# A change to a kernel

A Trainium2 kernel in Tile. Each change is traced through the code before it is run; then its result is given, and at the end why.

## The inputs

From the reference program:

~~~python
D_MODEL = 1024
BATCH = 1
SEQ = 256
DEPTH = 1
CHUNK = 64
Q_BLOCK = 128
EPS = 1e-6
ROPE_THETA = 10000.0
DA_HEADS = 4
DA_HEAD_DIM = 64
DA_V_DIM = 2 * DA_HEAD_DIM
DA_QK_WIDTH = DA_HEADS * 2 * DA_HEAD_DIM
DA_WIDTH = DA_HEADS * DA_V_DIM
HG_HEADS = 4
HG_KEY_DIM = 128
HG_V_DIM = 128
HG_WIDTH = HG_HEADS * HG_KEY_DIM
N_BRANCHES = 2
IN_SPLITS = [DA_QK_WIDTH, DA_QK_WIDTH, DA_WIDTH,
             HG_WIDTH, HG_WIDTH, HG_HEADS * HG_V_DIM, HG_HEADS * HG_V_DIM,
             D_MODEL, D_MODEL]
IN_COLS = sum(IN_SPLITS)
N_EXPERTS = 32
TOP_K = 4
D_EXPERT = D_MODEL
SWIGLU_LIMIT = 7.0
SWIGLU_ALPHA = 1.702
MOE_BLOCK = 256
kernel_name = "hybrid_diffattn_hgrn2_moe_block"
_drawn_inputs = setup_inputs
def setup_inputs(seed: int = 0) -> dict:
    key = jax.random.key(seed)
    ks = jax.random.split(key, 32)
    nrm = lambda k, shape, s: jax.random.normal(k, shape, jnp.float32) * s
    gain = lambda k, shape: 1.0 + 0.05 * jax.random.normal(k, shape, jnp.float32)
    L, D, E = DEPTH, D_MODEL, N_EXPERTS
    return {
        "x": nrm(ks[0], (BATCH, SEQ, D), 1.0),
        "c": nrm(ks[1], (BATCH, D), 1.0),
        "w_mod": nrm(ks[2], (L, D, 6 * D), 0.5 * D ** -0.5),
        "b_mod": nrm(ks[3], (L, 6 * D), 0.02),
        "norm_pre_mix": gain(ks[4], (L, D)),
        "norm_post_mix": gain(ks[5], (L, D)),
        "w_in": nrm(ks[6], (L, D, IN_COLS), D ** -0.5),
        "da_lambda_q1": nrm(ks[7], (L, DA_HEAD_DIM), 0.1),
        "da_lambda_k1": nrm(ks[8], (L, DA_HEAD_DIM), 0.1),
        "da_lambda_q2": nrm(ks[9], (L, DA_HEAD_DIM), 0.1),
        "da_lambda_k2": nrm(ks[10], (L, DA_HEAD_DIM), 0.1),
        "da_subln": gain(ks[11], (L, DA_V_DIM)),
        "hg_lb_logits": nrm(ks[12], (L + 1, HG_WIDTH), 0.1),
        "hg_norm": gain(ks[13], (L, HG_V_DIM)),
        "w_branch_a": nrm(ks[14], (L, DA_WIDTH, D), DA_WIDTH ** -0.5),
        "w_branch_b": nrm(ks[15], (L, HG_HEADS * HG_V_DIM, D), (HG_HEADS * HG_V_DIM) ** -0.5),
        "w_out": nrm(ks[16], (L, D, D), D ** -0.5),
        "norm_pre_ffn": gain(ks[17], (L, D)),
        "norm_post_ffn": gain(ks[18], (L, D)),
        "router_w": nrm(ks[19], (L, D, E), D ** -0.5),
        "router_b": nrm(ks[20], (L, E), 0.01),
        "w_gate_up": nrm(ks[21], (L, E, D, 2 * D_EXPERT), D ** -0.5),
        "b_gate_up": nrm(ks[22], (L, E, 2 * D_EXPERT), 0.02),
        "w_down": nrm(ks[23], (L, E, D_EXPERT, D), D_EXPERT ** -0.5),
        "b_down": nrm(ks[24], (L, E, D), 0.02),
    }
def setup_inputs(seed=0):
    import zlib
    import numpy as np
    out = dict(_drawn_inputs(seed))
    spreads = {}
    factors = {'da_lambda_q1': 2.699,
     'da_lambda_k1': 3.796,
     'da_lambda_q2': 8.0,
     'da_lambda_k2': 7.882,
     'hg_lb_logits': 5.893,
     'norm_post_ffn': 3.997,
     'router_b': 3.634,
     'b_gate_up': 8.0,
     'b_down': 8.0}
    for name, (base, spread) in spreads.items():
        noise = np.random.default_rng([zlib.crc32(name.encode()), seed]).standard_normal(out[name].shape)
        drawn = base * np.exp(spread * noise) if base else spread * noise
        out[name] = __import__('jax').numpy.asarray(drawn.astype(out[name].dtype))
    for name, factor in factors.items():
        out[name] = (out[name] * factor).astype(out[name].dtype)
    return out
~~~

## The kernel

This version passes the check below. Parts that the changes do not touch are left out, as marked.

~~~python
import math
from collections import deque
from contextlib import ExitStack
import numpy as np
import concourse.bass as bass
import concourse.tile as tile
from concourse import mybir
from concourse.masks import make_identity
from concourse._compat import with_exitstack
F32 = mybir.dt.float32
F32R = mybir.dt.float32r
BF16 = mybir.dt.bfloat16
# ... lines 13 to 17 left out
PSUM = bass.MemoryType.PSUM
P = 128
D = 1024
S = 256
KD = D // P
NT = S // P
NE = 32
TOPK = 4
DFF = 1024
H = 4
# ... lines 28 to 31 left out
CH = 64
C = 64
CA = 96
KI = 2
# ... lines 36 to 41 stand in the diff
    nc = tc.nc
    dump = dump or (lambda n, t: None)
    const = ctx.enter_context(tc.tile_pool(name="const", bufs=1, side="left"))
    arena = ctx.enter_context(tc.tile_pool(name="arena", bufs=1, side="left"))
    small = ctx.enter_context(tc.tile_pool(name="small", bufs=4, side="left"))
    lctx = ExitStack()
    late = lctx.enter_context(tc.tile_pool(name="late", bufs=1, side="right"))
    psa = ctx.enter_context(tc.tile_pool(name="psa", bufs=4, space=PSUM))
    psb = ctx.enter_context(tc.tile_pool(name="psb", bufs=2, space=PSUM))
    psc = ctx.enter_context(tc.tile_pool(name="psc", bufs=2, space=PSUM))
    def bank(pool, *shape):
        t = pool.tile([P, 512], F32, name="bank")
        if not shape:
            return t
# ... lines 56 to 62 stand in the diff
            held[i] = piece(i)
        return held[i]
    slots = deque()
    def use(*pieces):
        slots.clear()
        slots.extend(pieces)
    def chunk(src, *shape):
        i = slots.popleft()
        slots.append(i)
        v = part(piece(i), 0, *shape)
        nc.sync.dma_start(v, src)
        return v
    def part(t, off, *shape):
        t = ar(t) if isinstance(t, int) else t
        v = t[:, off : off + int(np.prod(shape))]
        if len(shape) == 2:
            return v.rearrange("p (a b) -> p a b", b=shape[1])
        if len(shape) == 3:
            return v.rearrange("p (a b c) -> p a b c", b=shape[1], c=shape[2])
        return v
    parts = deque((11, 12, 13))
    def split(v, n, m):
        hi = late.tile([P, 2048], F32R, name="hi", bufs=3).rearrange("p (a b) -> p a b", b=m)
        nc.scalar.copy(hi, v)
        lo = piece(parts[0], F32R).rearrange("p (a b) -> p a b", b=m)
        parts.rotate(-1)
# ... lines 89 to 96 left out
    as_rows = lambda ap: ap.rearrange("(r q) -> r q", q=P)
    one_row = lambda ap: ap.rearrange("(o q) -> o q", o=1)
    crow = late.tile([KD, P], F32, name="crow")
    nc.sync.dma_start(crow, as_rows(a["c"]))
    x = const.tile([P, NT, D], F32, name="x")
    nc.sync.dma_start(x, a["x"].rearrange("(t p) d -> p t d", p=P))
    vec = late.tile([P, P], F32, name="vec")
    nc.vector.memset(vec, 0.0)
    nc.scalar.dma_start(vec[32:48], as_rows(a["b_mod"][0 : 2 * D]))
    nc.scalar.dma_start(vec[0:8], as_rows(a["norm_pre_mix"]))
    nc.scalar.dma_start(vec[8:16], as_rows(a["norm_pre_ffn"]))
# ... lines 108 to 139 stand in the diff
    def rot(n, *shape):
        t, off, size, bufs = {"t0": (4, 0, 512, 2), "t1": (4, 1024, 512, 2), "t2": (5, 0, 512, 2), "at": (5, 1024, 256, 2)}[n]
        turn[n] = (turn.get(n, -1) + 1) % bufs
        return part(t, off + size * turn[n], *shape)
    def rstd_of(ss, n, dim):
        v = small.tile([P, 8], F32, name="rs_v")[:, :n]
        r = small.tile([P, 8], F32, name="rs_r")[:, :n]
        nc.vector.tensor_scalar(v, ss, 1.0 / dim, EPS, ALU.mult, ALU.add)
        nc.gpsimd.tensor_tensor(r, v, mhalf[:, :n], ALU.pow)
# ... lines 149 to 164 stand in the diff
    rx = rstd_of(ssx, NT, D)
    for t in range(NT):
        nc.vector.tensor_scalar(xn2[:, t], x[:, t], rx[:, t : t + 1], None, ALU.mult)
    sh1, sc1 = modc[:, 0:8], modc[:, 8:16]
    def mod_loads(h):
        ws = []
        for i in range(KD // 2):
            w = part(piece(slots.popleft()), 0, 2, 2, 512)
# ... lines 173 to 176 left out
    def mod_half(h, ws):
        pm = bank(psb)
        for i, w in enumerate(ws):
            for j in range(4):
                nc.tensor.matmul(pm[32 * j : 32 * j + 32], csx[:, 2 * i + j % 2], w[:, j // 2, j % 2], start=i == 0, stop=i == KD // 2 - 1)
        m = late.tile([P, 512], F32, name="modrow")
        nc.scalar.copy(m, pm)
        ptm = bank(psb, 4, P)
        for i in range(4):
            nc.tensor.transpose(ptm[:, i], m[:, i * P : (i + 1) * P], ident)
        src = ptm.rearrange("p i (m k r) -> p k m i r", m=2, k=2)[..., 0]
        of_half = lambda v: v.rearrange("p (m k) -> p m k", m=2)[:, :, 4 * h : 4 * h + 4]
        nc.vector.tensor_tensor(of_half(modc[:, 0:16]), src[:, 0], of_half(cols[:, 32:48]), ALU.add)
        nc.vector.tensor_tensor(of_half(modc[:, 0:16]), of_half(modc[:, 0:16]), src[:, 1], ALU.add)
        ks = slice(4 * h, 4 * h + 4)
        nc.vector.scalar_tensor_tensor(sa1[:, ks], sc1[:, ks], 1.0, npm[:, ks], ALU.add, ALU.mult)
    def transposed_cols(src, kp, pool):
        ph = bank(pool, 2, S)
        for k in range(2):
            for t in range(NT):
                nc.tensor.transpose(ph[:, k, t * P : (t + 1) * P], src[:, t, (2 * kp + k) * P : (2 * kp + k + 1) * P], ident)
        return ph
    hTh, hTl = (part(piece(i, F32R), 0, KD, S) for i in (14, 15))
    def normed(kp):
        ph = transposed_cols(xn2, kp, psc)
        f = late.tile([P, 512], F32, name="f", bufs=2).rearrange("p (k s) -> p k s", k=2)
        for i in range(2):
            ki = slice(2 * kp + i, 2 * kp + i + 1)
            nc.scalar.activation(hTh[:, 2 * kp + i], ph[:, i], AF.Identity, bias=sh1[:, ki], scale=sa1[:, ki])
            nc.vector.tensor_scalar(f[:, i], ph[:, i], sa1[:, ki], sh1[:, ki], ALU.mult, ALU.add)
        ks = slice(2 * kp, 2 * kp + 2)
# ... lines 208 to 212 left out
    def proj(w):
        pp = [bank(psa) for t in range(NT)]
        for kh, (wh, wl) in enumerate(w):
            for t in range(NT):
                ts = slice(t * P, (t + 1) * P)
# ... lines 218 to 221 left out
    def proj_T(pp, kh, w):
        wh, wl = w
        for h in range(H):
            hs = slice(h * P, (h + 1) * P)
# ... lines 226 to 231 left out
    for kp in (0, 1):
        normed(kp)
    use(8, 9)
    pf, pq = ([bank(psa, 2, S) for hp in range(2)] for i in range(2))
# ... lines 236 to 241 left out
    proj_T(pq, 0, wq)
    for kp in (2, 3):
        normed(kp)
    wf, wq = win_half(4, 1), win_half(3, 1)
# ... lines 246 to 257 stand in the diff
    bb = part(2, 0, 2, DFF)[0:96]
    hb = ar(3).bitcast(BF16)[0:96, 0:DFF]
    for n in range(2):
        ns = slice(n * DFF, (n + 1) * DFF)
        for i in range(3):
            nc.gpsimd.dma_start(bb[32 * i : 32 * i + 32, 0], a["b_gate_up"][:, ns])
        nc.gpsimd.tensor_copy(hb, bb[:, 0])
        nc.gpsimd.tensor_tensor(bb[:, 1], bb[:, 0], hb, ALU.subtract)
        nc.gpsimd.tensor_copy(bgu[0:32, ns], hb[0:32])
        nc.gpsimd.tensor_copy(bgu[32:64, ns], bb[32:64, 1])
# ... lines 268 to 336 stand in the diff
    nc.vector.tensor_scalar(olb, lb, -1.0, 1.0, ALU.mult, ALU.add)
    ft = t4("s0")
    for hp in range(2):
        nc.scalar.activation(ft[:, 2 * hp : 2 * hp + 2], pf[hp], AF.Sigmoid)
# ... lines 341 to 344 left out
    for h in range(H):
        nc.vector.tensor_scalar(ft[:, h], ft[:, h], olb[:, h : h + 1], lb[:, h : h + 1], ALU.mult, ALU.add)
    lf, kk_, reset, G = t4("s2"), t4("s3"), t4("s4"), t4("s5")
# ... lines 348 to 350 left out
    nc.vector.tensor_scalar(kk_, ft, -1.0, 1.0, ALU.mult, ALU.add)
    flat = lambda t: t.rearrange("p h s -> p (h s)")
    nc.vector.tensor_tensor_scan(flat(G), flat(reset), flat(lf), 0.0, ALU.mult, ALU.add)
    eG, qt = t4("s6"), t4("s7")
# ... lines 355 to 357 left out
    nc.scalar.activation(kt, G, AF.Exp, scale=-1.0)
    nc.vector.tensor_tensor(kt, kk_, kt, ALU.mult)
    by_chunk = lambda t: t.rearrange("p h (n c) -> p (h n) c", c=CH)
    nc.vector.tensor_tensor(by_chunk(kd), by_chunk(G)[:, :, CH - 1 : CH].to_broadcast([P, 4 * H, CH]), by_chunk(G), ALU.subtract)
    nc.scalar.activation(kd, kd, AF.Exp)
    nc.vector.tensor_tensor(kd, kk_, kd, ALU.mult)
    def roped(i, dst):
        pp = proj(win(i))
        for t in range(NT):
            t1, t2 = rot("t0", 8, 2, 32), rot("t1", 8, 2, 32)
            p4 = pp[t].rearrange("p (g z r) -> p g z r", g=8, z=2)
            cs = rope[:, 0, t].rearrange("p (z r) -> p z r", z=2)
            sn = rope[:, 1, t].rearrange("p (z r) -> p z r", z=2)
            for z in range(2):
                nc.vector.tensor_tensor(t1[:, :, z], p4[:, :, z], cs[:, z : z + 1].to_broadcast([P, 8, 32]), ALU.mult)
                nc.vector.tensor_tensor(t2[:, :, z], p4[:, :, 1 - z], sn[:, z : z + 1].to_broadcast([P, 8, 32]), ALU.mult)
            r = rot("t2", 512)
            nc.gpsimd.tensor_tensor(r, t1.rearrange("p g z r -> p (g z r)"), t2.rearrange("p g z r -> p (g z r)"), ALU.add)
            pr = bank(psb, H, P)
            for h in range(H):
# ... lines 378 to 390 stand in the diff
        for h in range(H):
            nc.tensor.transpose(pk[:, h], kd[:, h, t * P : (t + 1) * P], ident)
        nc.scalar.copy(kdn[:, t], pk)
    cm = late.tile([P, P], F32, name="cm")
    nc.gpsimd.affine_select(out=cm, in_=ones, pattern=[[1, P]], compare_op=ALU.is_ge, fill=0.0, base=0, channel_multiplier=-1)
    nc.gpsimd.memset(cm[0:CH, CH:P], 0.0)
    cmask = part(5, 1536, H, P).bitcast(I32)
    nc.gpsimd.tensor_copy(cmask, cm[:, None, :].to_broadcast([P, H, P]))
    AT = home("s0", NT, H, P)
    nc.gpsimd.memset(AT, 0.0)
    for t in range(NT):
        pa = bank(psb, H, P)
        for h in range(H):
            sl = slice(t * P, (t + 1) * P)
            nc.tensor.matmul(pa[:, h], kt[:, h, sl], qt[:, h, sl], start=True, stop=True)
        nc.vector.copy_predicated(AT[:, t], cmask, pa)
    St = part(3, 0, 3, H, P)
    eG4 = eG.rearrange("p h (n c) -> p h n c", c=CH)
    for n in range(3):
        pd = bank(psc, H, P)
# ... lines 411 to 414 left out
            nc.vector.tensor_copy(St[:, 0], pd)
        else:
            for h in range(H):
                nc.vector.scalar_tensor_tensor(St[:, n, h], St[:, n - 1, h], eG4[:, h, n, CH - 1 : CH], pd[:, h], ALU.mult, ALU.add)
# ... lines 419 to 430 stand in the diff
                for i in range(2):
                    h = 2 * hp + i
                    nc.tensor.matmul(ps[:, i], qT[64 * m : 64 * m + 64, h, b * P : (b + 1) * P], kT[64 * m : 64 * m + 64, h, 0:nk], start=True, stop=True)
                nc.vector.memset(ps[0:CH, :, nk - CH : nk], NEG)
                nm = small.tile([P, 2], F32, name="nm")
                nc.vector.tensor_reduce(nm, ps, AX.X, ALU.max)
                nc.vector.tensor_scalar(nm, nm, -0.125, None, ALU.mult)
# ... lines 438 to 446 stand in the diff
        for h in range(H):
            nc.vector.scalar_tensor_tensor(ab[:, h], pb[:, h, 1], cf[:, h : h + 1], pb[:, h, 0], ALU.mult, ALU.add)
        an.append(ab)
        den.append(ri)
    def head_rstd(src):
# ... lines 452 to 454 left out
        nc.vector.tensor_reduce(ss, sq5.rearrange("p (h v) -> p h v", h=H), AX.X, ALU.add)
        return rstd_of(ss, H, P)
    sg = home("s2", NT, 512)
    for t, pg in enumerate(proj(win(6))):
        nc.scalar.activation(sg[:, t], pg, AF.Sigmoid)
        nc.vector.tensor_tensor(sg[:, t], pg, sg[:, t], ALU.mult)
    aside(2)
    yb = home("s4", NT, 512)
    for t in range(NT):
        po = bank(psc, H, P)
        for h in range(H):
            hs = slice(h * P, (h + 1) * P)
# ... lines 467 to 472 left out
        for h in range(H):
            hs = slice(h * P, (h + 1) * P)
            nc.vector.scalar_tensor_tensor(yb[:, t, hs], po[:, h], r[:, h : h + 1], sg[:, t, hs], ALU.mult, ALU.mult)
    siga, sigb = xn2, acc
    def gate(i, dst, n):
# ... lines 478 to 484 stand in the diff
        for h in range(H):
            pat = bank(psb, b + 1, P)
            for s in range(b + 1):
                nc.tensor.transpose(pat[:, s], an[b][:, h, s * P : (s + 1) * P], ident)
            at = rot("at", b + 1, P)
            nc.scalar.copy(at, pat)
# ... lines 491 to 493 left out
        for h in range(H):
            nc.vector.tensor_scalar(oo[:, h], po[:, h], den[b][:, h, 0:1], None, ALU.mult)
        r = head_rstd(oo)
# ... lines 497 to 503 stand in the diff
        dst = piece(i, F32R)
        dh, dl = part(dst, 0, H, S), part(dst, 1024, H, S)
        for t in range(NT):
            ts = slice(t * P, (t + 1) * P)
            pr = bank(psb, H, P)
            for h in range(H):
                nc.tensor.transpose(pr[:, h], src[:, t, h * P : (h + 1) * P], ident)
            f = late.tile([P, 512], F32, name="f", bufs=2).rearrange("p (h s) -> p h s", h=H)
            nc.scalar.activation(f, pr, AF.Copy, scale=scale)
# ... lines 513 to 519 stand in the diff
    gate(10, sigb, 1)
    for n in range(2):
        ns = slice(512 * n, 512 * (n + 1))
        wb, wa = [split(chunk(rows(a[w], 0, 4)[:, :, ns], 4, 512), 4, 512) for w in ("w_branch_b", "w_branch_a")]
        for t in range(NT):
            ts = slice(t * P, (t + 1) * P)
            for (wh, wl), (yh, yl), sig in ((wb, yT[0], sigb), (wa, yT[1], siga)):
                pp = bank(psa)
                for h in range(H):
                    mm3(pp, (yh[:, h, ts], yl[:, h, ts]), (wh[:, h], wl[:, h]), h == 0, h == H - 1)
# ... lines 530 to 536 stand in the diff
    for kp in range(KD // 2):
        ph = transposed_cols(mg, kp, psa)
        ks = slice(2 * kp, 2 * kp + 2)
        nc.scalar.copy(mTh[:, ks], ph)
        nc.vector.tensor_tensor(mTl[:, ks], ph, mTh[:, ks].bitcast(F32), ALU.subtract)
    py = [[bank(psa) for n in range(2)] for t in range(NT)]
    for n in range(2):
        wo = [split(chunk(rows(a["w_out"], 512 * kh, 4)[:, :, 512 * n : 512 * (n + 1)], 4, 512), 4, 512) for kh in range(2)]
        for t in range(NT):
            ts = slice(t * P, (t + 1) * P)
# ... lines 547 to 549 left out
    rwm = late.tile([P, KD, NE], F32, name="rwm")
    nc.vector.tensor_tensor(rwm, rw, sa2.unsqueeze(2).to_broadcast([P, KD, NE]), ALU.mult)
    pl = bank(psb, NE)
    for k in range(KD):
# ... lines 554 to 560 stand in the diff
        yz = [late.tile([P, 512], F32, name="f", bufs=2) for n in range(2)]
        for n in range(2):
            nc.scalar.activation(junk(), py[t][n], AF.Square, accum_out=ss2[:, n : n + 1])
            nc.vector.tensor_tensor(yz[n], py[t][n], gw1[:, 512 * n : 512 * (n + 1)], ALU.mult)
        ss1 = small.tile([P, 1], F32, name="ss1")
        nc.vector.tensor_tensor(ss1, ss2[:, 0:1], ss2[:, 1:2], ALU.add)
        r = rstd_of(ss1, 1, D)
        for n in range(2):
# ... lines 569 to 605 stand in the diff
    for t in range(NT):
        pr = bank(psb, NE)
        if t:
# ... lines 609 to 638 stand in the diff
        for t in range(NT):
# ... lines 640 to 660 stand in the diff
        nc.vector.tensor_scalar(u, u, LIMIT, -LIMIT, ALU.min, ALU.max)
        nc.vector.tensor_tensor(s, g, s, ALU.mult)
        nc.vector.scalar_tensor_tensor(s, u, 1.0, s, ALU.add, ALU.mult)
# ... lines 664 to 666 left out
    def gate_up(e, xg, wg, cnt):
        pg, pu, po = bank(psa), bank(psa), bank(psa)
        places = [(pg, 0), (pg, C), (pu, 0), (pu, C)]
        def main(ks):
            for k in ks:
                for q, (pp, r) in enumerate(places):
                    last = nc.tensor.matmul(pp[r : r + C], xg[:, k, :C], wg[k][:, 0, 512 * q : 512 * (q + 1)],
                                            start=False, stop=k == KD - 1, skip_group_check=True)
            return last
        for q, (pp, r) in enumerate(places):
            nc.tensor.matmul(pp[r : r + C], sel[:, e : e + 1].to_broadcast([96, C]), bgu[:, 512 * q : 512 * (q + 1)],
                             start=True, stop=False, skip_group_check=True)
        for kp in range(KD // KI):
            ks = range(KI * kp, KI * kp + KI)
            if kp < KD // KI - 1:
                main(ks)
            with tc.If(cnt > C):
                if kp == 0:
                    for q in range(4):
                        nc.tensor.matmul(halves(po[32 * q : 32 * q + 32]), sel[:, e : e + 1].to_broadcast([96, 32]), quarter(bgu, q),
                                         start=True, stop=False, skip_group_check=True)
                for k in ks:
                    for q in range(4):
                        nc.tensor.matmul(halves(po[32 * q : 32 * q + 32]), xg[:, k, C:CA], quarter(wg[k][:, 0], q),
                                         start=False, stop=k == KD - 1, skip_group_check=True)
        return pg, pu, po, main(ks)
    def transposed(act, at, n):
        pt = bank(psb, n, P)
        for j in range(n):
            last = nc.tensor.transpose(pt[:, j], act[:, j * P : (j + 1) * P], ident)
        nc.scalar.copy(at, pt)
        return last
    def down(at, wd, n0=0):
        py = bank(psb)
        for kk in range(KD):
# ... lines 702 to 710 left out
    def weighted_pair(e, gt):
# ... lines 712 to 715 left out
        def turn():
            pt = bank(psc, 2, S)
            for n in range(2):
                for t in range(NT):
                    last = nc.tensor.transpose(pt[:, n, t * P : (t + 1) * P], gd[:, t, n : n + 2].rearrange("p z c -> p (z c)"), ident)
            nc.scalar.copy(gt, pt)
            return last
        return turn
    def combine_pair(gt, y):
        def part(t, n):
            ns = slice(512 * n, 512 * (n + 1))
            pc = bank(psc)
            last = nc.tensor.matmul(pc, gt[:, n, t * P : (t + 1) * P], y[:, n], start=True, stop=True)
            nc.vector.tensor_tensor(acc[:, t, ns], acc[:, t, ns], pc, ALU.add)
            return last
        return [lambda t=t, n=n: part(t, n) for t in range(NT) for n in range(2)]
    def more(e, so, wd):
# ... lines 733 to 739 left out
        gto = mo.tile([P, S], F32, name="gto", bufs=1)
        nc.scalar.copy(gto, pt)
        py = bank(psb)
        for kk in range(KD):
# ... lines 744 to 748 left out
        nc.scalar.copy(yo, py[:, 0:256])
        for c in range(4):
            pc = bank((psc, psb)[c % 2], NT, 256)
            for t in range(NT):
                nc.tensor.matmul(pc[:, t], gto[32 * c : 32 * c + 32, t * P : (t + 1) * P], yo[32 * c : 32 * c + 32], start=True, stop=True)
            cs = slice(256 * c, 256 * (c + 1))
            nc.vector.tensor_tensor(acc[:, :, cs], acc[:, :, cs], pc, ALU.add)
    def rest_of(e, s0):
        xr = mo.tile([P, KD, EB * CA], F32, name="xg")
        oh = onehot(e, 1, s0, P)
        for kp in range(KD // 2):
            gather(oh, xr, kp)
        wg = [chunk(rows(a["w_gate_up"][e], P * k, 1), 1, 2 * DFF) for k in range(KD)]
        pp = [bank(psa) for q in range(4)]
        for q in range(4):
            nc.tensor.matmul(pp[q], sel[:, e : e + 1].to_broadcast([96, P]), bgu[:, 512 * q : 512 * (q + 1)], start=True, stop=False)
            for k in range(KD):
                nc.tensor.matmul(pp[q], xr[:, k, :P], wg[k][:, 0, 512 * q : 512 * (q + 1)], start=False, stop=k == KD - 1)
        wd = [chunk(rows(a["w_down"][e], 2 * P * i, 2), 2, D) for i in range(4)]
        ar_ = mo.tile([P, 2, 4, P], F32, name="y", bufs=1)
        for h in range(2):
            s = mo.tile([P, 512], F32, name="s", bufs=1)
            transposed(swiglu(pp[h], pp[2 + h], s), ar_[:, h], 4)
        gd = mo.tile([P, NT, 3, C], F32, name="gd", bufs=1)
        gt = mo.tile([P, 2, S], F32, name="gt", bufs=1)
        pt = bank(psc, S)
        for t in range(NT):
            gv = gd[:, t, 0:2].rearrange("p z c -> p (z c)")
            weigh(gv.unsqueeze(1), e, t, s0)
            nc.tensor.transpose(pt[:, t * P : (t + 1) * P], gv, ident)
        nc.scalar.copy(gt[:, 0], pt)
        for n in range(2):
            ns = slice(512 * n, 512 * (n + 1))
            py = bank(psb)
            for kk in range(KD):
                nc.tensor.matmul(py, ar_[:, kk // 4, kk % 4], wd[kk // 2][:, kk % 2, ns], start=kk == 0, stop=kk == KD - 1)
            y = mo.tile([P, 512], F32, name="s", bufs=1)
            nc.scalar.copy(y, py)
            for t in range(NT):
# ... lines 788 to 795 stand in the diff
        j = e % EB
        cnt = nc.values_load(counts[0:1, e : e + 1], engines=[ET.PE, ET.Activation, ET.DVE], min_val=0, max_val=S)
        wg = [chunk(rows(a["w_gate_up"][e], P * k, 1), 1, 2 * DFF) for k in range(KD)]
        pg, pu, po, last = gate_up(e, xg[:, :, j * CA : (j + 1) * CA], wg, cnt)
        act = swiglu(pg, pu, mo.tile([P, 512], F32, name="s", bufs=1))
        if j == 0:
            fill = combine_pair(*pend) if pend is not None else []
# ... lines 803 to 816 stand in the diff
            last = transposed(act, at, 4)
        with tc.issue_after(last.ins):
            for g in fill[-1:]:
                last = g()
        so = mo.tile([P, 256], F32, name="so", bufs=1)
        with tc.If(cnt > C):
            swiglu(po[:, 0:256], po[:, 256:512], so)
        wd = [chunk(rows(a["w_down"][e], 2 * P * i, 2), 2, D) for i in range(4)]
        py = down(at, wd, C * j)
        for n in range(2):
            r = (C * j + C * n) % P
            nc.scalar.copy(y[r : r + C, n], py[r : r + C])
        with tc.If(cnt > C):
            more(e, so, wd)
        if j == EB - 1:
            xg, pend = xgn, (gt, y)
# ... lines 833 to 835 left out
    with tc.If(nc.values_load(counts[0:1, NE : NE + 1], engines=engines, min_val=0, max_val=S) > CA):
        for e in range(NE):
            cnt = nc.values_load(counts[0:1, e : e + 1], engines=engines, min_val=0, max_val=S)
            with tc.If(cnt > CA):
# ... lines 840 to 851 stand in the diff
    pos = np.arange(S, dtype=np.float32)
    inv = np.float32(10000.0) ** (-np.arange(0, 64, 2, dtype=np.float32) / np.float32(64))
    ang = (pos[:, None] * inv[None, :].astype(np.float32)).astype(np.float32)
    cos, sin = np.cos(ang).astype(np.float32), np.sin(ang).astype(np.float32)
    return np.concatenate([cos, cos], axis=1), np.concatenate([-sin, sin], axis=1)
_SHAPES = {
    "x": (S, D), "c": (D,), "w_mod": (D, 6 * D), "b_mod": (6 * D,), "norm_pre_mix": (D,), "norm_post_mix": (D,),
    "w_in": (D, 5632), "da_lambda_q1": (64,), "da_lambda_k1": (64,), "da_lambda_q2": (64,), "da_lambda_k2": (64,),
    "da_subln": (128,), "hg_lb_logits": (D,), "hg_norm": (128,), "w_branch_a": (512, D), "w_branch_b": (512, D),
    "w_out": (D, D), "norm_pre_ffn": (D,), "norm_post_ffn": (D,), "router_w": (D, NE), "router_b": (NE,),
    "w_gate_up": (NE, D, 2 * DFF), "b_gate_up": (NE, 2 * DFF), "w_down": (NE, DFF, D), "b_down": (NE, D),
}
def kernel(**inputs):
# ... lines 865 to 871 left out
    for n, v in host.items():
        arrays[f"in_{n}_dram"] = v
        args[n] = nc.dram_tensor(f"in_{n}_dram", v.shape, mybir.dt.from_np(v.dtype), kind="ExternalInput").ap()
    out = nc.dram_tensor("out_0_dram", (S, D), F32, kind="ExternalOutput").ap()
# ... lines 876 to 878 left out
    return r.results[0]["out_0_dram"].reshape(1, S, D)
~~~

## The check

Each version is built for the chip and then run in the instruction-level simulator with its race detector on. The run must end, and the outputs must be finite and agree with the reference within bounds. A version can fail by a data race, a semaphore race, a deadlock, NaN or inf, wrong values, a read of memory that it has not written, or a refusal by the build. The simulator fills memory that was never written with NaN and refuses most reads of bytes that still belong to an earlier tile. Tile gives a tile its slot at its first write; tiles of one tag take their slots in the order in which the code first writes them, while other ready work may be reordered; a deadlock over slots is found when the kernel is built.

## Change 1, to the kernel above

~~~diff
--- before.py
+++ after.py
@@ -36,6 +36,7 @@
 EB = 2
 BIG = 3.0e38
 NA = 16
+NM = 2
 NEG = float(np.finfo(np.float32).min)
 @with_exitstack
 def kernel_body(ctx, tc, a, out, dump=None):
@@ -56,7 +57,7 @@
         if len(shape) == 2:
             return t[:, : shape[0] * shape[1]].rearrange("p (a b) -> p a b", b=shape[1])
         return t[:, : shape[0]]
-    piece = lambda i, dt=F32: arena.tile([P, 2048], dt, name="piece", tag=f"ar{i}")
+    piece = lambda i, dt=F32: (arena if i < NA else mo).tile([P, 2048], dt, name="piece", tag=f"ar{i}", bufs=1)
     held = {}
     def ar(i):
         if i not in held:
@@ -108,32 +109,36 @@
     nc.scalar.dma_start(vec[16:24], as_rows(a["hg_lb_logits"]))
     nc.scalar.dma_start(vec[24:25], as_rows(a["da_subln"]))
     nc.scalar.dma_start(vec[25:26], as_rows(a["hg_norm"]))
-    nc.scalar.dma_start(vec[48:64], as_rows(a["b_mod"][3 * D : 5 * D]))
+    nc.scalar.dma_start(vec[48:72], as_rows(a["b_mod"][3 * D : 6 * D]))
+    nc.scalar.dma_start(vec[72:80], as_rows(a["b_mod"][2 * D : 3 * D]))
+    nc.scalar.dma_start(vec[80:88], as_rows(a["norm_post_ffn"]))
+    nc.scalar.dma_start(vec[88:96], as_rows(a["norm_post_mix"]))
     ident = const.tile([P, P], F32, name="ident")
     make_identity(nc, ident)
     mhalf = const.tile([P, 8], F32, name="mhalf")
     nc.gpsimd.memset(mhalf, -0.5)
-    ones = const.tile([P, P], F32, name="ones")
+    ones = late.tile([P, P], F32, name="ones")
     nc.gpsimd.memset(ones, 1.0)
-    lower = const.tile([P, P], F32, name="lower")
+    lower = late.tile([P, P], F32, name="lower")
     nc.gpsimd.affine_select(out=lower, in_=ones, pattern=[[1, P]], compare_op=ALU.is_gt, fill=0.0,
                             base=0, channel_multiplier=-1)
     iota = const.tile([P, S + CA], F32, name="iota")
-    nc.gpsimd.iota(iota, pattern=[[1, S + CA]], base=0, channel_multiplier=0, allow_small_or_imprecise_dtypes=True)
+    nc.gpsimd.iota(iota, pattern=[[1, S + CA]], base=1, channel_multiplier=0, allow_small_or_imprecise_dtypes=True)
     xn2 = const.tile([P, NT, D], F32, name="xn2")
     acc = const.tile([P, NT, D], F32, name="acc")
-    gw2 = const.tile([P, D], F32, name="gw2")
+    gw2 = const.tile([P, KD], F32, name="gw2")
+    s2 = late.tile([P, D], F32, name="s2")
     bgu = const.tile([96, 2 * DFF], BF16, name="bgu")
     sel = const.tile([96, NE], BF16, name="sel")
-    cols = const.tile([P, P], F32, name="cols")
+    cols = late.tile([P, P], F32, name="cols")
     modc = const.tile([P, 32], F32, name="modc")
-    sa1 = const.tile([P, KD], F32, name="sa1")
+    sa1 = late.tile([P, KD], F32, name="sa1")
     sa2 = const.tile([P, KD], F32, name="sa2")
     posm = const.tile([P, NT, NE], F32, name="posm")
     gates = const.tile([P, NT, NE], F32, name="gates")
     counts = const.tile([1, NE + 1], I32, name="counts")
     homes = {"s0": (0, 0), "s1": (0, 1024), "s3": (1, 0), "s7": (1, 1024), "s4": (7, 0), "s8": (7, 1024),
-             "s2": (gw2, 0), "s5": (acc[:, 0], 0), "s6": (acc[:, 1], 0)}
+             "s2": (s2, 0), "s5": (acc[:, 0], 0), "s6": (acc[:, 1], 0)}
     home = lambda n, *shape: part(*homes[n], *shape)
     t4 = lambda n: home(n, H, S)
     turn = {}
@@ -149,16 +154,16 @@
         return r
     pt = bank(psb, KD)
     nc.tensor.transpose(pt, crow, ident[0:KD, 0:KD])
-    csil = const.tile([P, KD], F32, name="csil")
+    csil = late.tile([P, KD], F32, name="csil")
     first = nc.scalar.activation(csil, pt, AF.Sigmoid)
     nc.vector.tensor_tensor(csil, pt, csil, ALU.mult)
-    csx = const.tile([P, KD, 32], F32, name="csx")
+    csx = late.tile([P, KD, 32], F32, name="csx")
     nc.vector.tensor_copy(csx, csil.unsqueeze(2).to_broadcast([P, KD, 32]))
     pt = bank(psb, P)
     nc.tensor.transpose(pt, vec, ident)
     nc.vector.tensor_copy(cols, pt)
     npm, npf = cols[:, 0:8], cols[:, 8:16]
-    ssx = const.tile([P, NT], F32, name="ssx")
+    ssx = late.tile([P, NT], F32, name="ssx")
     with tc.issue_after(first.ins):
         for t in range(NT):
             nc.scalar.activation(part(2, t * D, D), x[:, t], AF.Square, accum_out=ssx[:, t : t + 1])
@@ -246,12 +251,12 @@
     lamv = late.tile([P, 4, 64], F32, name="lamv")
     for i, n in enumerate(("da_lambda_q1", "da_lambda_q2", "da_lambda_k1", "da_lambda_k2")):
         nc.sync.dma_start(lamv[:, i], one_row(a[n]).to_broadcast([P, 64]))
-    rope = const.tile([P, 2, NT, 64], F32, name="rope")
+    rope = late.tile([P, 2, NT, 64], F32, name="rope")
     nc.sync.dma_start(rope[:, 0], a["rope_cos"].rearrange("(t p) d -> p t d", p=P))
     nc.sync.dma_start(rope[:, 1], a["rope_sin"].rearrange("(t p) d -> p t d", p=P))
-    rw = const.tile([P, KD, NE], F32, name="rw")
+    rw = late.tile([P, KD, NE], F32, name="rw")
     nc.sync.dma_start(rw, a["router_w"].rearrange("(k p) e -> p k e", p=P))
-    rb = const.tile([P, NE], F32, name="rb")
+    rb = late.tile([P, NE], F32, name="rb")
     nc.sync.dma_start(rb, one_row(a["router_b"]).to_broadcast([P, NE]))
     proj_T(pf, 1, wf)
     proj_T(pq, 1, wq)
@@ -268,69 +273,73 @@
         nc.gpsimd.tensor_copy(hb[64:96], bb[64:96, 1])
         nc.gpsimd.tensor_tensor(bb[64:96, 1], bb[64:96, 1], hb[64:96], ALU.subtract)
         nc.gpsimd.tensor_copy(bgu[64:96, ns], bb[64:96, 1])
-    selr = const.tile([96, NE], F32, name="selr")
+    selr = late.tile([96, NE], F32, name="selr")
     nc.gpsimd.memset(selr, 0.0)
     for i in range(3):
         nc.gpsimd.affine_select(out=selr, in_=selr, pattern=[[-1, NE]], compare_op=ALU.not_equal, fill=1.0,
                                 base=-32 * i, channel_multiplier=1)
     nc.gpsimd.tensor_copy(sel, selr)
-    def vec_sum(c0, rest, biased=False):
+    def vec_sum(c0, rest):
         ga = home("s8", D)
         def step(kk):
-            if kk == 0 and biased:
-                nc.gpsimd.memset(ga, 0.0)
-                nc.gpsimd.dma_start(ga[0:1], one_row(a["b_mod"][c0 : c0 + D]))
             w = chunk(rows(a["w_mod"], kk * 2 * P, 2)[:, :, c0 : c0 + D], 2, D)
             for k in range(2):
-                s = csil[:, 2 * kk + k : 2 * kk + k + 1]
-                if kk + k or biased:
-                    nc.vector.scalar_tensor_tensor(ga, w[:, k], s, ga, ALU.mult, ALU.add)
+                c = csil[:, 2 * kk + k : 2 * kk + k + 1]
+                if kk + k:
+                    nc.vector.scalar_tensor_tensor(ga, w[:, k], c, ga, ALU.mult, ALU.add)
                 else:
-                    nc.vector.tensor_scalar(ga, w[:, k], s, None, ALU.mult)
-        return [lambda kk=kk: step(kk) for kk in range(KD // 2 - 1)] + [lambda: (step(KD // 2 - 1), rest(ga))]
-    def to_cols(dst, bias):
-        def rest(ga):
+                    nc.vector.tensor_scalar(ga, w[:, k], c, None, ALU.mult)
+        def last():
             pc = bank(psb, KD)
             for k in range(KD):
                 nc.tensor.matmul(pc[:, k : k + 1], ga[:, k * P : (k + 1) * P], ones[:, 0:1], start=True, stop=True)
-            nc.vector.tensor_tensor(dst, pc, bias, ALU.add)
-        return rest
-    def to_rows(weight, dst):
-        def rest(ga):
-            nc.gpsimd.dma_start(dst, one_row(a[weight]).to_broadcast([P, D]))
-            for n in range(2):
-                ns = slice(512 * n, 512 * (n + 1))
-                pg = bank(psb)
-                nc.tensor.matmul(pg, ones, ga[:, ns], start=True, stop=True)
-                nc.vector.tensor_tensor(dst[:, ns], pg, dst[:, ns], ALU.mult)
-        return rest
+            rest(pc)
+        return [lambda kk=kk: step(kk) for kk in range(KD // 2)] + [last]
+    def rows_of(v, pool):
+        banks = [bank(pool) for n in range(2)]
+        for k in range(KD):
+            nc.tensor.matmul(banks[k // 4][:, k % 4 * P : (k % 4 + 1) * P], v[:, k : k + 1].to_broadcast([P, P]), ident, start=True, stop=True)
+        return banks
     sh2, sc2 = modc[:, 16:24], modc[:, 24:32]
+    gw1c = late.tile([P, KD], F32, name="gw1c")
     gw1 = home("s4", D)
-    side = deque(vec_sum(3 * D, to_cols(sh2, cols[:, 48:56])) + vec_sum(4 * D, to_cols(sc2, cols[:, 56:64]))
-                 + vec_sum(5 * D, to_rows("norm_post_ffn", gw2), True) + vec_sum(2 * D, to_rows("norm_post_mix", gw1), True))
+    def shift(pc):
+        nc.vector.tensor_tensor(sh2, pc, cols[:, 48:56], ALU.add)
+    def scale(pc):
+        nc.vector.tensor_tensor(sc2, pc, cols[:, 56:64], ALU.add)
+        nc.vector.scalar_tensor_tensor(sa2, sc2, 1.0, npf, ALU.add, ALU.mult)
+    def gate2(pc):
+        nc.vector.tensor_tensor(gw2, pc, cols[:, 64:72], ALU.add)
+        nc.vector.tensor_tensor(gw2, gw2, cols[:, 80:88], ALU.mult)
+    def gate1(pc):
+        nc.vector.tensor_tensor(gw1c, pc, cols[:, 72:80], ALU.add)
+        nc.vector.tensor_tensor(gw1c, gw1c, cols[:, 88:96], ALU.mult)
+        for n, pg in enumerate(rows_of(gw1c, psb)):
+            nc.scalar.copy(gw1[:, 512 * n : 512 * (n + 1)], pg)
+    side = deque(vec_sum(3 * D, shift) + vec_sum(4 * D, scale) + vec_sum(5 * D, gate2) + vec_sum(2 * D, gate1))
     def aside(n):
         for _ in range(min(n, len(side))):
             side.popleft()()
     lamp = late.tile([P, 2, 64], F32, name="lamp")
     nc.vector.tensor_tensor(lamp, lamv[:, 0:2], lamv[:, 2:4], ALU.mult)
-    lams = const.tile([P, 4], F32, name="lams")
+    lams = late.tile([P, 4], F32, name="lams")
     nc.vector.tensor_reduce(lams[:, 0:2], lamp, AX.X, ALU.add)
-    lame = const.tile([P, 4], F32, name="lame")
+    lame = late.tile([P, 4], F32, name="lame")
     nc.scalar.activation(lame[:, 0:2], lams[:, 0:2], AF.Exp)
-    nlam = const.tile([P, 1], F32, name="nlam")
+    nlam = late.tile([P, 1], F32, name="nlam")
     nc.vector.tensor_tensor(nlam, lame[:, 1:2], lame[:, 0:1], ALU.subtract)
     nc.vector.tensor_scalar(nlam, nlam, -LAMBDA_INIT, None, ALU.add)
-    subs = const.tile([P, 1], F32, name="subs")
+    subs = late.tile([P, 1], F32, name="subs")
     nc.vector.tensor_scalar(subs, cols[:, 24:25], 1.0 - LAMBDA_INIT, None, ALU.mult)
-    lbm = const.tile([P, H], F32, name="lbm")
+    lbm = late.tile([P, H], F32, name="lbm")
     nc.vector.tensor_tensor(lbm, cols[:, 16:20], cols[:, 20:24], ALU.max)
-    lbd = const.tile([P, 2, H], F32, name="lbd")
+    lbd = late.tile([P, 2, H], F32, name="lbd")
     nc.vector.tensor_tensor(lbd[:, 0], cols[:, 16:20], lbm, ALU.subtract)
     nc.vector.tensor_tensor(lbd[:, 1], cols[:, 20:24], lbm, ALU.subtract)
-    lbe = const.tile([P, 2, H], F32, name="lbe")
+    lbe = late.tile([P, 2, H], F32, name="lbe")
     nc.scalar.activation(lbe, lbd, AF.Exp)
-    lb = const.tile([P, H], F32, name="lb")
-    olb = const.tile([P, H], F32, name="olb")
+    lb = late.tile([P, H], F32, name="lb")
+    olb = late.tile([P, H], F32, name="olb")
     nc.vector.tensor_tensor(lb, lbe[:, 0], lbe[:, 1], ALU.add)
     nc.vector.reciprocal(lb, lb)
     nc.vector.tensor_tensor(lb, lb, lbe[:, 0], ALU.mult)
@@ -378,13 +387,15 @@
                 nc.tensor.transpose(pr[:, h], r[:, h * P : (h + 1) * P], ident)
             nc.scalar.copy(dst[:, :, t * P : (t + 1) * P], pr)
     qT, kT = t4("s2"), t4("s4")
+    aside(1)
     roped(0, qT)
+    aside(2)
     roped(1, kT)
     aside(2)
     vi = home("s3", NT, 512)
     for t, pp in enumerate(proj(win(5))):
         nc.scalar.copy(vi[:, t], pp)
-    aside(2)
+    aside(3)
     kdn = home("s5", NT, H, P)
     for t in range(NT):
         pk = bank(psb, H, P)
@@ -419,12 +430,12 @@
     va = home("s1", NT, 512)
     for t, pp in enumerate(proj(win(2))):
         nc.scalar.copy(va[:, t], pp)
-    aside(2)
+    aside(3)
     an, den = [], []
     for b in range(NT):
         nk = (b + 1) * P
         pb = part(2, 0, H, 2 * nk).rearrange("p h (m s) -> p h m s", m=2) if b else home("s6", H, 2 * nk).rearrange("p h (m s) -> p h m s", m=2)
-        sm = const.tile([P, H, 2], F32, name=f"sm{b}")
+        sm = late.tile([P, H, 2], F32, name=f"sm{b}")
         for hp in range(2):
             for m in range(2):
                 ps = bank(psb, 2, nk)
@@ -438,9 +449,9 @@
                 for i in range(2):
                     h = 2 * hp + i
                     nc.scalar.activation(pb[:, h, m], ps[:, i], AF.Exp, bias=nm[:, i : i + 1], scale=0.125, accum_out=sm[:, h, m : m + 1])
-        ri = const.tile([P, H, 2], F32, name=f"ri{b}")
+        ri = late.tile([P, H, 2], F32, name=f"ri{b}")
         nc.vector.reciprocal(ri, sm)
-        cf = const.tile([P, H], F32, name=f"cf{b}")
+        cf = late.tile([P, H], F32, name=f"cf{b}")
         nc.vector.tensor_tensor(cf, sm[:, :, 0], ri[:, :, 1], ALU.mult)
         nc.vector.tensor_scalar(cf, cf, nlam, None, ALU.mult)
         ab = home("s5", H, nk) if b else part(3, 1536, H, nk)
@@ -478,7 +489,7 @@
         for t, pp in enumerate(proj(win(i))):
             nc.scalar.activation(dst[:, t, 512 * n : 512 * (n + 1)], pp, AF.Sigmoid)
     gate(7, siga, 0)
-    aside(3)
+    aside(2)
     ya = home("s0", NT, 512)
     for b in range(NT):
         po = bank(psc, H, P)
@@ -497,7 +508,7 @@
         for h in range(H):
             nc.vector.tensor_scalar(ya[:, b, h * P : (h + 1) * P], oo[:, h], r[:, h : h + 1], None, ALU.mult)
     gate(8, siga, 1)
-    aside(3)
+    aside(2)
     slots.remove(6)
     yT = []
     for src, i, scale in ((yb, 1, cols[:, 25:26]), (ya, 6, subs)):
@@ -513,7 +524,7 @@
             nc.scalar.copy(dh[:, :, ts], f)
             nc.vector.tensor_tensor(dl[:, :, ts], f, dh[:, :, ts].bitcast(F32), ALU.subtract)
         yT.append((dh, dl))
-    aside(2)
+    aside(3)
     for i, t in enumerate((0, 2, 3, 4, 5)):
         slots.insert(2 + i, t)
     gate(9, sigb, 0)
@@ -530,7 +541,6 @@
                 nc.vector.tensor_tensor(sig[:, t, ns], pp, sig[:, t, ns], ALU.mult)
             nc.vector.tensor_tensor(siga[:, t, ns], siga[:, t, ns], sigb[:, t, ns], ALU.add)
     mg = siga
-    nc.vector.scalar_tensor_tensor(sa2, sc2, 1.0, npf, ALU.add, ALU.mult)
     slots.insert(2, 1)
     slots.insert(3, 6)
     mTh, mTl = hTh, hTl
@@ -554,7 +564,7 @@
         nc.tensor.matmul(pl, sh2[:, k : k + 1].to_broadcast([P, P]), rw[:, k], start=k == 0, stop=k == KD - 1)
     nc.vector.tensor_tensor(rb, pl, rb, ALU.add)
     junk = lambda: late.tile([P, 512], BF16, name="junk", bufs=2)
-    mask = const.tile([P, NT, NE], F32, name="mask")
+    mask = late.tile([P, NT, NE], F32, name="mask")
     for t in range(NT):
         ss2 = small.tile([P, 2], F32, name="ss2")
         sx = small.tile([P, 2], F32, name="sx")
@@ -569,37 +579,33 @@
             ns = slice(512 * n, 512 * (n + 1))
             nc.vector.scalar_tensor_tensor(x[:, t, ns], yz[n], r, x[:, t, ns], ALU.mult, ALU.add)
             nc.scalar.activation(junk(), x[:, t, ns], AF.Square, accum_out=sx[:, n : n + 1])
+        hT2 = acc[:, t].rearrange("p (k s) -> p k s", k=KD)
+        for n in range(2):
+            ph = bank(psc, 4, P)
+            for k in range(4):
+                nc.tensor.transpose(ph[:, k], x[:, t, (4 * n + k) * P : (4 * n + k + 1) * P], ident)
+            (nc.vector.tensor_copy if n else nc.scalar.copy)(hT2[:, 4 * n : 4 * n + 4], ph)
         sx1 = small.tile([P, 1], F32, name="sx1")
         nc.vector.tensor_tensor(sx1, sx[:, 0:1], sx[:, 1:2], ALU.add)
         r2 = rstd_of(sx1, 1, D)
-        hT2 = acc[:, t].rearrange("p (k s) -> p k s", k=KD)
-        for n in range(2):
-            ns = slice(512 * n, 512 * (n + 1))
-            nc.vector.tensor_scalar(xn2[:, t, ns], x[:, t, ns], r2, None, ALU.mult)
-            ph = bank(psc, 4, P)
-            for k in range(4):
-                nc.tensor.transpose(ph[:, k], xn2[:, t, (4 * n + k) * P : (4 * n + k + 1) * P], ident)
-            if n:
-                nc.vector.tensor_copy(hT2[:, 4 * n : 4 * n + 4], ph)
-            else:
-                nc.scalar.copy(hT2[:, 4 * n : 4 * n + 4], ph)
+        nc.vector.tensor_scalar(xn2[:, t], x[:, t], r2, None, ALU.mult)
         pl = bank(psb, NE)
         for k in range(KD):
             nc.tensor.matmul(pl, hT2[:, k], rwm[:, k], start=k == 0, stop=k == KD - 1)
-        lg = const.tile([P, NE], F32, name=f"lg{t}")
-        nc.vector.tensor_tensor(lg, pl, rb, ALU.add)
-        top = const.tile([P, 8], F32, name=f"top{t}")
+        lg = late.tile([P, NE], F32, name=f"lg{t}")
+        nc.vector.scalar_tensor_tensor(lg, pl, r2, rb, ALU.mult, ALU.add)
+        top = late.tile([P, 8], F32, name=f"top{t}")
         nc.vector.max(top, lg)
-        nv = const.tile([P, 1], F32, name=f"nv{t}")
+        nv = late.tile([P, 1], F32, name=f"nv{t}")
         nc.vector.tensor_scalar(nv, top[:, 0:1], -1.0, None, ALU.mult)
         nc.vector.memset(top[:, TOPK:8], BIG)
-        rep = const.tile([P, NE], F32, name=f"rep{t}")
+        rep = late.tile([P, NE], F32, name=f"rep{t}")
         nc.vector.match_replace(rep, top, lg, -BIG)
         nc.vector.tensor_tensor(mask[:, t], rep, lg, ALU.not_equal)
-        ex = const.tile([P, NE], F32, name=f"ex{t}")
+        ex = late.tile([P, NE], F32, name=f"ex{t}")
         nc.scalar.activation(ex, lg, AF.Exp, bias=nv)
         nc.vector.tensor_tensor(ex, ex, mask[:, t], ALU.mult)
-        gs = const.tile([P, 1], F32, name=f"gs{t}")
+        gs = late.tile([P, 1], F32, name=f"gs{t}")
         nc.vector.tensor_reduce(gs, ex, AX.X, ALU.add)
         nc.vector.reciprocal(gs, gs)
         nc.vector.tensor_scalar(gates[:, t], ex, gs, None, ALU.mult)
@@ -609,30 +615,35 @@
             nc.tensor.matmul(pr, ones, mask[:, 0], start=True, stop=False)
         nc.tensor.matmul(pr, lower, mask[:, t], start=t == 0, stop=True)
         nc.vector.scalar_tensor_tensor(posm[:, t], pr, 1.0, mask[:, t], ALU.add, ALU.mult)
-        nc.vector.tensor_scalar(posm[:, t], posm[:, t], -1.0, None, ALU.add)
     pr = bank(psb, NE)
     for t in range(NT):
         nc.tensor.matmul(pr, ones, mask[:, t], start=t == 0, stop=t == NT - 1)
     nc.vector.tensor_copy(counts[:, 0:NE], pr[0:1])
     nc.vector.tensor_reduce(counts[:, NE : NE + 1], pr[0:1], AX.X, ALU.max)
-    for i, t in enumerate((14, 15, 11, 12, 13)):
+    for i, t in enumerate((14, 15, 11, 12, 13, 7)):
         slots.insert(2 + i, t)
     lctx.close()
     mo = ctx.enter_context(tc.tile_pool(name="mo", bufs=2, side="right", reuse_waits="tile"))
-    bdn = home("s8", D)[0:NE]
-    nc.gpsimd.dma_start(bdn, a["b_down"])
-    def start_acc():
+    for i in range(NM):
+        slots.insert(8 + i, NA + i)
+    nc.gpsimd.memset(acc, 0.0)
+    def down_bias():
+        bdn = mo.tile([P, KD, EB * CA], F32, name="xg").rearrange("p k c -> p (k c)")[0:NE, 0:D]
+        nc.sync.dma_start(bdn, a["b_down"])
         gT = mo.tile([NE, S], F32, name="gT", tag="gto", bufs=1)
-        pg = bank(psc, S)
-        for t in range(NT):
-            nc.tensor.transpose(pg[0:NE, t * P : (t + 1) * P], gates[:, t], ident)
-        nc.scalar.copy(gT, pg[0:NE])
-        for t in range(NT):
-            for n in range(2):
-                pc = bank(psc)
-                nc.tensor.matmul(pc, gT[:, t * P : (t + 1) * P], bdn[:, 512 * n : 512 * (n + 1)], start=True, stop=True)
-                nc.vector.tensor_copy(acc[:, t, 512 * n : 512 * (n + 1)], pc)
-        slots.insert(2, 7)
+        def turn():
+            pg = bank(psc, S)
+            for t in range(NT):
+                last = nc.tensor.transpose(pg[0:NE, t * P : (t + 1) * P], gates[:, t], ident)
+            nc.scalar.copy(gT, pg[0:NE])
+            return last
+        def part(t, n):
+            ns = slice(512 * n, 512 * (n + 1))
+            pc = bank(psc)
+            last = nc.tensor.matmul(pc, gT[:, t * P : (t + 1) * P], bdn[:, ns], start=True, stop=True)
+            nc.vector.tensor_tensor(acc[:, t, ns], acc[:, t, ns], pc, ALU.add)
+            return last
+        return [turn] + [lambda t=t, n=n: part(t, n) for t in range(NT) for n in range(2)]
     def onehot(e0, ne, s0, n):
         oh = mo.tile([P, NT, EB, CA], F32, name="oh")
         oh = oh.rearrange("p t e c -> p t (e c)")[:, :, : ne * n].rearrange("p t (e c) -> p t e c", c=n)
@@ -640,21 +651,22 @@
             nc.vector.tensor_tensor(oh[:, t], iota[:, None, s0 : s0 + n].to_broadcast([P, ne, n]),
                                     posm[:, t, e0 : e0 + ne].unsqueeze(2).to_broadcast([P, ne, n]), ALU.is_equal)
         return oh.rearrange("p t e c -> p t (e c)")
-    def gather(oh, xg, kp):
-        n = oh.shape[2]
-        ph = bank(psc, 2, n)
+    def gather(oh, xg, kp, c0=0, c1=None):
+        cs = slice(c0, c1 or oh.shape[2])
+        ph = bank(psc, 2, cs.stop - c0)
         for j in range(2):
             k = 2 * kp + j
             for t in range(NT):
-                last = nc.tensor.matmul(ph[:, j], xn2[:, t, k * P : (k + 1) * P], oh[:, t], start=t == 0, stop=t == NT - 1)
+                last = nc.tensor.matmul(ph[:, j], xn2[:, t, k * P : (k + 1) * P], oh[:, t, cs], start=t == 0, stop=t == NT - 1)
         k = 2 * kp
-        nc.scalar.activation(xg[:, k, :n], ph[:, 0], AF.Identity, bias=sh2[:, k : k + 1], scale=sa2[:, k : k + 1])
-        nc.vector.tensor_scalar(xg[:, k + 1, :n], ph[:, 1], sa2[:, k + 1 : k + 2], sh2[:, k + 1 : k + 2], ALU.mult, ALU.add)
+        nc.scalar.activation(xg[:, k, cs], ph[:, 0], AF.Identity, bias=sh2[:, k : k + 1], scale=sa2[:, k : k + 1])
+        nc.vector.tensor_scalar(xg[:, k + 1, cs], ph[:, 1], sa2[:, k + 1 : k + 2], sh2[:, k + 1 : k + 2], ALU.mult, ALU.add)
         return last
-    def gather_batch(e0):
+    def gather_batch(e0, parts=1):
         xg = mo.tile([P, KD, EB * CA], F32, name="xg")
         oh = onehot(e0, EB, 0, CA)
-        return xg, [lambda kp=kp: gather(oh, xg, kp) for kp in range(KD // 2)]
+        n = EB * CA // parts
+        return xg, [lambda kp=kp, c0=c0: gather(oh, xg, kp, c0, c0 + n) for c0 in range(0, EB * CA, n) for kp in range(KD // 2)]
     def swiglu(g, u, s):
         nc.vector.tensor_scalar(g, g, LIMIT, None, ALU.min)
         nc.scalar.activation(s, g, AF.Sigmoid, scale=ALPHA)
@@ -788,8 +800,8 @@
                 pc = bank(psc)
                 nc.tensor.matmul(pc, gt[:, 0, t * P : (t + 1) * P], y, start=True, stop=True)
                 nc.vector.tensor_tensor(acc[:, t, ns], acc[:, t, ns], pc, ALU.add)
-    xg, todo = gather_batch(0)
-    for g in todo:
+    xg, first = gather_batch(0, EB)
+    for g in first[: KD // 2]:
         g()
     pend = None
     for e in range(NE):
@@ -803,14 +815,17 @@
             gt = mo.tile([P, 2, S], F32, name="gt", bufs=1)
             fill.insert(2, weighted_pair(e, gt))
             y = mo.tile([P, 2, 512], F32, name="y", bufs=1)
-            xgn, todo = gather_batch(e + EB) if e + EB < NE else (None, [])
+            if e == 0:
+                fill += first[KD // 2 :]
+            if e + EB < NE:
+                xgn, todo = gather_batch(e + EB)
+            else:
+                xgn, todo = None, down_bias()
             fill += todo[:1]
         else:
             fill = todo[1:]
         at = mo.tile([P, 4, P], F32, name="actT", bufs=1)
         with tc.issue_after(last.ins):
-            if e == 0:
-                start_acc()
             for g in fill[:-1]:
                 last = g() or last
         with tc.issue_after(last.ins):
@@ -840,12 +855,15 @@
                 rest_of(e, CA)
                 with tc.If(cnt > CA + P):
                     rest_of(e, CA + P)
+    rows2 = rows_of(gw2, psa)
     for t in range(NT):
         sq = mo.tile([P, D], BF16, name="fsq", tag="gt", bufs=1)
         ss = small.tile([P, 1], F32, name="fss")
         nc.scalar.activation(sq, acc[:, t], AF.Square, accum_out=ss)
         r = rstd_of(ss, 1, D)
-        nc.vector.scalar_tensor_tensor(acc[:, t], acc[:, t], r, gw2, ALU.mult, ALU.mult)
+        for n in range(2):
+            ns = slice(512 * n, 512 * (n + 1))
+            nc.vector.scalar_tensor_tensor(acc[:, t, ns], acc[:, t, ns], r, rows2[n], ALU.mult, ALU.mult)
         nc.vector.tensor_tensor(x[:, t], x[:, t], acc[:, t], ALU.add)
         nc.sync.dma_start(out[t * P : (t + 1) * P, :], x[:, t])
 def _rope_tables():
~~~

### Trace

1. The diff in order:
   - `NM = 2`; `piece` takes indices 16 and up from `mo`, with `bufs=1`.
   - `vec` rows 48:96 receive more biases and norms.
   - Many `const` tiles move to `late`. `gw2` becomes [P, 8], and home "s2" becomes a new late tile. `iota` has base 1.
   - `vec_sum` always ends in column sums. `rows_of` broadcasts columns to rows through PSUM, and the four rests are `shift`, `scale`, `gate2` and `gate1`.
   - The `aside` counts change, and `sa2` is computed earlier.
   - The router transposes unnormalized `x` and applies `r2` to the logits. `posm` loses its -1.
   - Slots 7, 16 and 17 join the ring. `acc` is zeroed with memset.
   - `start_acc` becomes `down_bias` (tags "xg" and "gto", PSUM `psc`), run at the end of the expert loop.
   - `gather` takes a column range; batch 0 is gathered in two parts.
   - The tail multiplies by `rows2` from `psa`.

2. Vector rows. `vec[48:72]` takes 3D..6D, so 5D sits at 64:72. `vec[72:80]` takes 2D, and 80:88 and 88:96 take the post norms. `gate2` reads 64:72 and 80:88; `gate1` reads 72:80 and 88:96. The indices match.

3. Side work. Each `vec_sum` has 4 steps plus `last`, so 20 entries stand in `side`. The printed calls are 1+2+2+3+3+2+2+2+3 = 20. The first three calls finish `shift` (5), the next two (6) finish `scale` and start the 5D sum, and the following two finish `gate2`. The last nine-call total leaves `gate1` in the final `aside(3)`, after the `yT` loop has read `yb` in home "s4". `gw1` therefore overwrites a home whose reader precedes it. Rebinding the name `scale` in the `yT` loop does not matter, since the deque already holds the function.

4. `rows_of`. For k=0, 3 and 7 the outputs are bank 0 columns 0:128, bank 0 columns 384:512 and bank 1 columns 384:512. With the broadcast column as stationary operand and `ident` moving, out[m, n] = v[n, k], which is the row wanted. In `psb` the two banks need both slots; does `pc` block them? It is read into `gw1c` before either bank is written, so its slot frees first. The tail uses two of the four `psa` banks, and its multiply has a single PSUM input, which is within the Trainium skill's PSUM rule for VectorE.

5. Router. `rwm` carries `sa2`, and `lg = pl * r2 + rb` scales each token after the product; this equals the product on normalized rows. `xn2[:, t]` is still written before `gather` reads it. `hT2` is `acc[:, t]`, and the later gpsimd memset covers the same bytes after the matmuls, a tracked dependency.

6. Positions. `posm` is now (count+1)*mask: 0 for an unchosen token, 1 for the first. `iota` starts at 1, so column 0 matches 1 and 0 never matches. At s0 = 224 with n = 128 the slice ends at 352 = S+CA, inside the tile. The unseen helper lines that compare them are not guessed at.

7. Lifetimes. After `lctx.close()` the printed code reads `ident`, `mhalf`, `iota`, `modc`, `sa2`, `posm`, `gates`, `counts`, `sel`, `bgu`, `gw2`, `xn2`, `acc` and `x`, all still in `const`. `piece(16)` is first called after `mo` exists. Piece 7's held tile is last read through `gw1` in the token loop, before slot 7 enters the ring.

8. Space in the expert phase. Arena is 131072 bytes. Const is about 31552: 24576 for `x`, `xn2` and `acc`, 4096 for `bgu`, 1408 for `iota`, 512 for `ident`, and about 960 for the small ones. Small is about 1152. Mo: xg 12288, oh 3072, s 2048, actT 2048, so 1024, gt 2048, y 4096, gd 1536, gto 1024, and pieces 16384, which gives 45568. `yo` (256 columns) adds 1024. The total is about 210368 of about 212,800. Some tiles of `more` are in left-out lines, so the sum stays incomplete, though it shows no overflow.

9. First trips of the expert loop. `gather_batch(0, 2)` gives n = 96 and eight closures. Four run at once for columns 0:96, which is what e=0 reads. At e=0 the other four go into `fill`, and e=1 reads 96:192 after them. At e=2 the fill is four combines, one weight turn and one gather; nothing is left over.

10. Last trips. At e=30, j=0 and `e + EB < NE` is 32 < 32, false, so `xgn, todo = None, down_bias()`. `bdn` takes the second of two "xg" slots: batch 28/29 is finished and batch 30/31 holds the other. Then `fill += todo[:1]` puts `turn` last, and `for g in fill[-1:]` runs it at e=30. `turn` does `nc.scalar.copy(gT, pg[0:NE])`, the first write of `gT = mo.tile([NE, S], F32, name="gT", tag="gto", bufs=1)`. That takes the only "gto" slot.

11. Who reads `gT`, and when? The matmuls in `part(t, n)`, which are `todo[1:]`. They run under `else: fill = todo[1:]`, at j=1, e=31. Between lies the end of e=30: `with tc.If(cnt > C): more(e, so, wd)`. Inside it stand `gto = mo.tile([P, S], F32, name="gto", bufs=1)` and `nc.scalar.copy(gto, pt)`. Does `gto` share the tag? Its name is its default tag, "gto", the one `gT` names explicitly, and bufs is 1 for both. The block is built whatever the runtime count.

12. Could the readers of `gT` be moved ahead of that block? The e=31 fill, but for its last entry, is under `tc.issue_after(last.ins)`, with `last` the final main matmul of `gate_up(31)`. That matmul accumulates on PE after `gate_up(31)`'s own If blocks. Those conditional blocks come after `more(30)`'s block, and an If is scheduled as one unit that outside instructions cannot enter. So `gto`'s first write in `more(30)` needs `gT` released; `gT`'s release needs the four part matmuls of e=31; and those stand behind `more(30)`. The cycle closes. In the earlier code `start_acc` wrote and read `gT` inside e=0, before `more(0)`, so the slot came free in time.

13. Does another "gto" slot exist? Only one, and first writes of a tag keep code order, so `gto` of e=30 cannot go ahead of `gT`. The suspicion stands.

14. Weighing. Arithmetic, indices, lifetimes and the `psb` banks hold up. The slot cycle on "gto" between e=30 and e=31 does not depend on data or timing, and would be met while the kernel is built, before any value is computed. The forecast is a deadlock over that slot.

Verdict before the run: it deadlocks (chance of passing: 8 in 100).

### Result

The version deadlocked.

~~~text
DeadlockException: Deadlock detected!
Tile gto_9742 (needed by I-9730, BassTileConditionalBlock from kernel.py::844) is waiting for a slot of tag 'gto' (without tag= or offset=, a tile's tag is its name) of pool 'mo' (bufs=1); all of that tag's slots are held by gT_9666.
Tile so_9927 (needed by I-9928, BassTileConditionalBlock from kernel.py::837) is waiting for a slot of tag 'so' (without tag= or offset=, a tile's tag is its name) of pool 'mo' (bufs=1); all of that tag's slots are held by so_9696.
If the tiles on a line above must be live at the same time, raise bufs= for their tag or give some of them another tag.
  line 894, in kernel: with _tile.TileContext(nc) as tc:
~~~

## Trying a fix

Steps 10 to 13 found this fault: gT_9666 is the `gT` of `down_bias`, gto_9742 the `gto` of `more(30)`, both on the one 'gto' slot. The line for so_9927 follows from it: so_9696 stays held until `more(30)` runs. A free slot of another tag suffices.

~~~diff
--- before.py
+++ after.py
@@ -631,5 +631,5 @@
         bdn = mo.tile([P, KD, EB * CA], F32, name="xg").rearrange("p k c -> p (k c)")[0:NE, 0:D]
         nc.sync.dma_start(bdn, a["b_down"])
-        gT = mo.tile([NE, S], F32, name="gT", tag="gto", bufs=1)
+        gT = mo.tile([NE, S], F32, name="gT", tag="oh")
         def turn():
             pg = bank(psc, S)
~~~

At e=30 no `onehot` is built, and batch 30's tile was last read at e=29, so an 'oh' slot is free. `gT` needs 1024 bytes and an 'oh' slot holds 1536, so no space is added. `rest_of` writes the tag only after `gT` has been read. The risks are a left-out use of the tag, the incomplete space total and the altered router arithmetic, which no run has yet compared. These weigh moderately. Chance of passing: 85 in 100.

The patched version passed the check.

The pass confirms that the patch cures the deadlock, and no second fault showed in the check; the patched version was not run on a chip. `gT` fits an existing "oh" slot, so the sum of step 8 does not grow. Nothing of the change is given up. A tag of its own, which no run has tried, would take 1024 bytes more: 211392 of about 212,800 before the left-out tiles of `more`, so it may not fit.

## Why change 1 failed

Tiles of one tag are first written in code order, and a `bufs=1` tag gives up its slot only after the last use of the tile in it. The order of first writes is stated under "The check", the message states who holds the slot, and the order of the uses comes from the code.

The `part` calls cannot all go ahead of `more(30)`: their `psc` banks follow its banks in tag order. The earlier `start_acc` wrote and read `gT` wholly at e=0.

On a chip. The build stops while the instructions are being ordered, so no program exists and nothing reaches a chip.

The trace in hindsight. The forecast was right, and steps 10, 11 and 13 hold. In step 12, "Those conditional blocks come after `more(30)`'s block" is code order, and its force in the scheduler was assumed; the `psc` banks, and the adds to `acc` that follow those of `more(30)`, carry the cycle without it.
Step 8 could not count the left-out tiles of `more`. The pass settles its open space doubt for the patched version, where `gT` adds no slot of its own.

To carry over. When a tile of a `bufs=1` tag is moved or its write and reads are pulled apart, list every tile of that tag, default names included, whose first write falls in code order between that tile's first write and its last use. Such a tile deadlocks the build if the last use cannot go ahead of it.
